# A change to a kernel

A Trainium2 kernel in Tile for eight cores. Each change is traced through the code before it is run; then its result is given, and at the end why.

## The inputs

From the reference program:

~~~python
D_MODEL = 1024
BATCH = 1
SEQ = 1024
DEPTH = 2
N_AB_LAYERS = (DEPTH + 1) // 2
N_C_LAYERS = DEPTH // 2
RG_WIDTH = D_MODEL
RG_BLOCKS = 8
RG_BLOCK_DIM = RG_WIDTH // RG_BLOCKS
RG_CONV = 4
RG_C = 8.0
HG_WIDTH = D_MODEL
HG_HEAD_DIM = 128
HG_HEADS = HG_WIDTH // HG_HEAD_DIM
HG_CHUNK = 64
AB_IN_WIDTH = 2 * RG_WIDTH + 4 * HG_WIDTH
AB_MIX_WIDTH = RG_WIDTH + HG_WIDTH
AB_SPLITS = [RG_WIDTH, 2 * RG_WIDTH, 2 * RG_WIDTH + HG_WIDTH,
             2 * RG_WIDTH + 2 * HG_WIDTH, 2 * RG_WIDTH + 3 * HG_WIDTH]
RW_WIDTH = 2 * D_MODEL
RW_HEAD_DIM = 64
RW_HEADS = RW_WIDTH // RW_HEAD_DIM
RW_LORA = 64
RMS_EPS = 1e-6
GN_EPS = 64e-5
kernel_name = "hybrid_rglru_hgrn2_rwkv7_trunk"
_first_inputs = setup_float32
_narrow_inputs = setup_float32
~~~

The reference program's inputs, by name, type and shape, before any split over the cores:

~~~text
x: bfloat16 [1, 1024, 1024]
ab_norm_g: bfloat16 [1, 1024]
ab_w_in: bfloat16 [1, 1024, 6144]
rg_conv_w: bfloat16 [1, 4, 1024]
rg_conv_b: bfloat16 [1, 1024]
rg_w_a: bfloat16 [1, 8, 128, 128]
rg_b_a: bfloat16 [1, 1024]
rg_w_x: bfloat16 [1, 8, 128, 128]
rg_b_x: bfloat16 [1, 1024]
rg_lambda: bfloat16 [1, 1024]
hg_lb_logits: bfloat16 [2, 1024]
hg_norm_g: bfloat16 [1, 128]
ab_w_out: bfloat16 [1, 2048, 1024]
c_norm_g: bfloat16 [1, 1024]
c_mu: bfloat16 [1, 6, 1024]
c_w_r: bfloat16 [1, 1024, 2048]
c_w_k: bfloat16 [1, 1024, 2048]
c_w_v: bfloat16 [1, 1024, 2048]
c_w_g: bfloat16 [1, 1024, 2048]
c_w0: bfloat16 [1, 2048]
c_w1: bfloat16 [1, 1024, 64]
c_w2: bfloat16 [1, 64, 2048]
c_a0: bfloat16 [1, 2048]
c_a1: bfloat16 [1, 1024, 64]
c_a2: bfloat16 [1, 64, 2048]
c_k_k: bfloat16 [1, 2048]
c_k_a: bfloat16 [1, 2048]
c_r_k: bfloat16 [1, 32, 64]
c_lnx_g: bfloat16 [1, 2048]
c_lnx_b: bfloat16 [1, 2048]
c_w_o: bfloat16 [1, 2048, 1024]
final_g: bfloat16 [1024]
~~~

## The kernel

This version passes the check below. Parts that the changes do not touch are left out, as marked.

~~~python
import math
from contextlib import ExitStack
from concourse import bass, mybir
from concourse import masks as cmasks
from concourse.libnrt import (
    TRN2_NUM_CORES_PER_NODE,
    PhysicalAddress,
    get_dma_mask_from_physical,
    logical_to_physical_core_id,
)
BF = mybir.dt.bfloat16
F32 = mybir.dt.float32
AF = mybir.ActivationFunctionType
OP = mybir.AluOpType
G8 = [list(range(8))]
AX = ("core_a", "core_b", "hbm")
W = 130
NEG = -math.exp(-0.5)
SLOTS = [1, 2, 4, 3, 5, 6, 7]
def input_shard_spec():
    return {
        "rg_conv_w": (None, None, AX),
# ... lines 23 to 43 left out
PA = [
# ... lines 45 to 52 left out
PB = [
# ... lines 54 to 84 left out
def flat_rows(ap, n):
    nd = len(ap.shape)
    f = ap[tuple(slice(None) for _ in range(nd))].flatten()
    return f.rearrange("(r f) -> r f", r=n)
def kernel(tc, ins, outs):
    nc = tc.nc
    V, S, P, T = nc.vector, nc.scalar, nc.gpsimd, nc.tensor
    pid = nc.partition_id()
    E = mybir.EngineType
    CORE3 = {E.Activation, E.DVE, E.PE, E.Pool}
    def mm(out, lhsT, rhs, start=True, stop=True):
        T.matmul(out, lhsT, rhs, start=start, stop=stop, skip_group_check=True)
    def act(out, in_, func, bias=None, scale=1.0, accum_out=None):
        kw = {}
        if bias is not None:
            kw["bias"] = bias
        if accum_out is not None:
            kw["accum_out"] = accum_out
        S.activation(out, in_, func, scale=scale, **kw)
    def ln_exp():
        S.preload_act_table_set("natural_log_exp_and_others")
    def exp_tanh():
        S.preload_act_table_set("exp_and_others")
    def warm(ps, src, n):
        for _ in range(n):
            mm(ps, ident[:], src)
    def flat(x):
        return x.rearrange("p a b -> p (a b)")
    def blk(x):
        return x.rearrange("p (c t) -> p c t", c=8)
    def blk4(x):
        return x.rearrange("p (c t) -> p c t", c=4)
    def a2a(out, in_, pattern, after=None):
        with tc.collective(replica_groups=G8, shared_outs=[out], sems=1) as cc:
            (recv,) = cc.sems
            inc = cc.remote_dma_broadcast_einops(out, in_, remote_sem=recv, **pattern)
            if after is not None:
                after()
            cc.wait_inc(recv, inc, acquire=[out])
    AG = dict(repeat="R p a f -> S p a R f")
    H = [slice(0, 512), slice(512, 1024)]
    HB = [slice(0, 4), slice(4, 8)]
    st_all = ExitStack()
    with st_all:
# ... lines 129 to 135 left out
        ident = cp.tile([128, 128], BF, name="ident")
        prowA = cp.tile([128, 128], BF, name="prowA")
        prowB = cp.tile([128, 128], BF, name="prowB")
        eps = cp.tile([128, 6], F32, name="eps")
        wrk = [wp.tile([128, 8, 256], BF, name=f"wrk{i}") for i in range(3)]
        wrk.append(wg_.tile([128, 8, 256], BF, name="wrk3"))
        lora1 = hp.tile([128, 8, 128], BF, name="lora1")
        lora2 = wp.tile([128, 256], BF, name="lora2")
        wab = wp.tile([128, 2, 128], BF, name="wab")
        wout = wop.tile([128, 16, 1024], BF, name="wout")
        xown = hp.tile([128, 1024], BF, name="xown")
        xh = hp.tile([8, 1024], BF, name="xh")
        esel = hp.tile([8, W], BF, name="esel")
        ish = hp.tile([128, W], BF, name="ish")
        yg = hp.tile([128, 2, 8, W], BF, name="yg")
        DM = hp.tile([128, 32, 128], BF, name="DM")
        DI = {2: 0, 1: 8, 4: 16, 0: 24}
        hT = rp.tile([128, 8, W], BF, name="hT")
        lT = rp.tile([128, 8, 128], BF, name="lT")
        xig = rp.tile([128, 8, 128], BF, name="xig")
        GG = [rp.tile([128, 8], F32, name=f"GG{p}") for p in range(2)]
        hc = rp.tile([128, 16], F32, name="hc")
        m2 = cp.tile([128, 256], BF, name="m2")
        mL = cp.tile([128, 128], BF, name="mL")
        ones = cp.tile([128, 128], BF, name="ones")
        obd = cp.tile([128, 128], BF, name="obd")
        obdh = cp.tile([128, 128], BF, name="obdh")
        cbd = cp.tile([128, 128], BF, name="cbd")
        bdm = cp.tile([128, 2, 128], BF, name="bdm")
        idp = cp.tile([128, 64], BF, name="idp")
        esrc = cp.tile([8, 9], BF, name="esrc")
        PC = {}
# ... lines 168 to 172 left out
        pcols = [cp.tile([128, npar[s_]], F32, name=f"pcol{s_}") for s_ in range(2)]
        def col(name, i=0, n=1):
            s_, o = PC[name]
            return pcols[s_][:, o + i : o + i + n]
        def diag(out, cols, n):
            P.affine_select(
                out=out,
                in_=cols.unsqueeze(2).broadcast_to([128, n, 128]),
                compare_op=OP.is_equal,
                fill=0.0,
                base=0,
                pattern=[[0, n], [-1, 128]],
                channel_multiplier=1,
            )
        lwstk, hpstk = ExitStack(), ExitStack()
        hph = hpstk.enter_context(tc.psum_pool(name="hph", bufs=1))
        with lwstk:
            lw = lwstk.enter_context(tc.sbuf_pool(name="l1w", bufs=1))
            win = [lw.tile([128, 8, 128], BF, name=f"win{j}") for j in range(6)]
            xnT = lw.tile([128, 8, 8, 128], BF, name="xnT")
            def ldw(j):
                nc.sync.dma_start(
                    out=win[j][:],
                    in_=ins["ab_w_in"][0, :, bass.ds(pid * 128 + j * 1024, 128)].rearrange("(k p) f -> p k f", p=128),
                )
# ... lines 198 to 201 left out
            ):
                gbc = xp.tile([128, 1024], BF, name="gbc")
                xn = xp.tile([128, 1024], BF, name="xn")
                xo = xp.tile([128, 8, 128], BF, name="xo")
# ... lines 206 to 230 left out
                ss = xp.tile([128, 1], F32, name="ss")
                rs = xp.tile([128, 1], F32, name="rs")
                junk = xp.tile([128, 1024], BF, name="junk")
# ... lines 234 to 236 left out
                tps = [xps.tile([128, 4, 128], BF, name="xps") for _ in range(2)]
# ... lines 238 to 243 left out
                wps = xps.tile([128, 512], F32, name="wps")
# ... lines 245 to 247 left out
                def later():
                    P.memset(win[1][0:1, 0, 0:1], 0.0)
# ... lines 250 to 277 left out
            hps = [hph.tile([128, 3, W], F32, name=f"hps{i}") for i in range(3)]
            def hview(d):
                return hps[d // 3][:, d % 3, :]
            def hmix(c):
                for d in range(8):
                    for R_ in range(8):
                        mm(hview(d), wout[:, c * 8 + R_, d * 128 : d * 128 + 128], yg[:, c, R_, :], start=False, stop=(R_ == 7 and c == 1))
            with (
                tc.sbuf_pool(name="l1", bufs=1) as lp,
                tc.psum_pool(name="pp", bufs=5) as pp,
                tc.manual_schedule(engines=CORE3),
            ):
                def pt(shape=None, dt=F32):
                    return pp.tile(shape or [128, 512], dt, name="pp")
# ... lines 292 to 294 left out
                dg = lp.tile([128, 4, 128], BF, name="dg")
                diag(dg[:], col("rg_conv_w", 0, 4), 4)
                sc = lp.tile([128, 16], F32, name="sc")
# ... lines 298 to 304 left out
                act(sc[:, 7:8], sc[:, 6:7], AF.Tanh, scale=0.5)
                V.tensor_tensor(sc[:, 3:4], sc[:, 1:2], sc[:, 2:3], OP.add)
                V.tensor_scalar(sc[:, 4:5], sc[:, 3:4], -4.0, None, OP.mult)
                V.tensor_scalar(sc[:, 11:12], col("rg_b_a"), 0.5, None, OP.mult)
                V.tensor_scalar(sc[:, 12:13], col("rg_b_x"), 0.5, None, OP.mult)
                V.tensor_scalar(sc[:, 13:14], col("hg_norm_g"), 0.5, None, OP.mult)
                V.tensor_scalar(sc[:, 7:8], sc[:, 7:8], 0.5, 0.5, OP.mult, OP.add)
                V.tensor_scalar(sc[:, 8:9], sc[:, 7:8], -0.5, 0.5, OP.mult, OP.add)
                V.tensor_scalar(sc[:, 9:10], sc[:, 8:9], -1.0, None, OP.mult)
                V.tensor_tensor(sc[:, 10:11], sc[:, 7:8], sc[:, 8:9], OP.add)
                def proj(j, n):
                    ps = pt()
                    for k in range(8):
                        mm(ps[:], win[j][:, k, :], flat(xnT[:, k])[:, H[n]], start=(k == 0), stop=(k == 7))
                    return ps
# ... lines 320 to 323 left out
                thf = lp.tile([128, 1024], F32, name="thf")
# ... lines 325 to 327 left out
                lf = lp.tile([128, 1024], F32, name="lf")
                ln_exp()
                act(lf[:], thf[:], AF.Ln, scale=sc[:, 8:9], bias=sc[:, 10:11])
                xa = lp.tile([128, 1028], BF, name="xa")
                P.memset(xa[:, 0:4], 0.0)
                ys = lp.tile([128, 2, 8, W], BF, name="ys")
                P.memset(ys[:, :, :, 0:2], 0.0)
                st = lp.tile([128, 8, 128], BF, name="st")
                P.memset(st[:, 0, :], 0.0)
                kf = lp.tile([128, 1024], F32, name="kf")
                cum = lp.tile([128, 1024], F32, name="cum")
                V.tensor_scalar(kf[:], thf[:], sc[:, 9:10], sc[:, 8:9], OP.mult, OP.add)
                ps = proj(0, 0)
                V.tensor_copy(xa[:, 4:516], ps[:])
                V.tensor_tensor_scan(cum[:], ones[:, 0:1].broadcast_to([128, 1024]), lf[:], 0.0, OP.mult, OP.add)
                ps = proj(0, 1)
                V.tensor_copy(xa[:, 516:1028], ps[:])
# ... lines 345 to 351 left out
                sga = lp.tile([128, 1024], BF, name="sga")
                sgb = lp.tile([128, 1024], BF, name="sgb")
                def silu(dst, n, ps):
                    sg = lp.tile([128, 512], F32, name="sg", tag="sgrr", bufs=2)
                    act(sg[:], ps[:], AF.Tanh, scale=0.5)
                    V.scalar_tensor_tensor(dst[:, H[n]], sg[:], 1.0, ps[:], OP.add, OP.mult)
                xc = lp.tile([128, 1024], BF, name="xc")
                for n in range(2):
                    ps = pt()
                    for j in range(4):
                        mm(ps[:], dg[:, j, :], xa[:, 1 + j + 512 * n : 1 + j + 512 * n + 512], start=(j == 0), stop=(j == 3))
                    V.tensor_scalar(xc[:, H[n]], ps[:], col("rg_conv_b"), None, OP.add)
                cumn = lp.tile([128, 8, 128], F32, name="cumn")
                cb = blk(cum[:])
                V.tensor_tensor(cumn[:], cb, cb[:, :, 63:64].broadcast_to([128, 8, 128]), OP.subtract)
                gg = lp.tile([128, 8], F32, name="gg")
# ... lines 368 to 370 left out
                thr = lp.tile([128, 1024], F32, name="thr")
                thi = lp.tile([128, 1024], BF, name="thi")
# ... lines 373 to 379 left out
                ep = lp.tile([128, 8, 128], F32, name="ep")
                en = lp.tile([128, 8, 128], F32, name="en")
                tl = lp.tile([128, 1024], F32, name="tl")
                a = lp.tile([128, 1024], F32, name="a", tag="cum")
                asq = lp.tile([128, 1024], F32, name="asq", tag="lf")
                gx = lp.tile([128, 1024], F32, name="gx", tag="thf")
                V.scalar_tensor_tensor(gx[:], thi[:], 1.0, xc[:], OP.add, OP.mult)
                act(tl[:], thr[:], AF.Tanh, scale=sc[:, 4:5], bias=sc[:, 4:5])
                ln_exp()
                act(en[:], cumn[:], AF.Exp, scale=-1.0)
                act(gg[:, 0:7], gg[:, 0:7], AF.Exp)
                ki = lp.tile([128, 8, 128], BF, name="ki")
                ke = lp.tile([128, 7, 128], BF, name="ke")
# ... lines 393 to 395 left out
                qd = lp.tile([128, 8, 128], BF, name="qd")
# ... lines 397 to 400 left out
                act(asq[:], a[:], AF.Square)
                V.scalar_tensor_tensor(asq[:], asq[:], 1.0, tl[:], OP.add, OP.mult)
                act(asq[:], asq[:], AF.Ln, scale=-1.0, bias=eps[:, 3:4])
                act(asq[:], asq[:], AF.Exp, scale=0.5, bias=eps[:, 4:5])
                vn = lp.tile([128, 8, 128], BF, name="vn")
# ... lines 406 to 412 left out
                ken = lp.tile([128, 7, 128], BF, name="ken")
# ... lines 414 to 418 left out
                sT = lp.tile([128, 8, 128], BF, name="sT")
# ... lines 420 to 426 left out
                hsf = lp.tile([128, 1024], F32, name="hsf", tag="lf")
                V.tensor_tensor_scan(hsf[:], a[:], gx[:], 0.0, OP.mult, OP.add)
                for c4 in range(2):
                    ps = pt([128, 4, 128])
# ... lines 431 to 434 left out
                    for c in range(4):
                        cc = c4 * 4 + c
                        if cc < 7:
                            V.scalar_tensor_tensor(st[:, cc + 1, :], st[:, cc, :], gg[:, cc : cc + 1], ps[:, c, :], OP.mult, OP.add)
                V.scalar_tensor_tensor(ys[:, 0, :, 2:W], blk(hsf[:]), 0.5, blk(sga[:]), OP.mult, OP.mult)
                V.tensor_copy(ys[:, 0, 1:8, 1:2], ys[:, 0, 0:7, W - 1 : W])
# ... lines 441 to 455 left out
                for c4 in range(2):
                    o2 = lp.tile([128, 512], BF, name="o2", bufs=2)
# ... lines 458 to 460 left out
                    rr = lp.tile([128, 512], F32, name="rr", bufs=2)
# ... lines 462 to 465 left out
                for c4 in range(2):
                    t_ = lp.tile([128, 512], F32, name="t", tag="sgrr", bufs=2)
# ... lines 468 to 481 left out
        lo = hq.tile([128, 128], BF, name="lo")
        xi = {i: hq.tile([128, 8, 128], BF, name=f"xi{i}") for i in (3, 0, 2, 1, 4)}
        xi[5] = xig
        vstk, tstk = ExitStack(), ExitStack()
        XV = {}
        with tc.psum_pool(name="ph", bufs=1) as ph, tc.manual_schedule(engines=CORE3):
            V.scalar_tensor_tensor(cbd[:], obd[:], -1.0 / 64, ident[:], OP.mult, OP.add)
            for p in range(2):
                V.tensor_scalar(hc[:, p : p + 1], col("c_w0", p), 0.5, None, OP.mult)
                V.tensor_scalar(hc[:, 2 + p : 3 + p], col("c_a0", p), 0.5, None, OP.mult)
                V.tensor_scalar(hc[:, 4 + p : 5 + p], col("c_k_a", p), 0.5, None, OP.mult)
                V.tensor_scalar(hc[:, 6 + p : 7 + p], col("c_k_a", p), -0.5, 1.0, OP.mult, OP.add)
                V.tensor_scalar(hc[:, 8 + p : 9 + p], col("c_lnx_g", p), 0.5, None, OP.mult)
                V.tensor_scalar(hc[:, 10 + p : 11 + p], col("c_lnx_b", p), 0.5, None, OP.mult)
            sps = ph.tile([128, 256], F32, name="sps")
            h2 = hq.tile([128, 8, W], BF, name="h2")
# ... lines 498 to 503 left out
            wps2 = ph.tile([128, 4, 128], F32, name="lerp", bufs=3)
            warm(flat(wps2[:]), wout[:, 0, 0:512], 10)
            rsb = hq.tile([128, W], F32, name="rsb")
# ... lines 507 to 509 left out
            u = hq.tile([128, 8, W], BF, name="u")
            dl = hq.tile([128, 8, 128], BF, name="dl")
# ... lines 512 to 515 left out
            def lerp(i, ns=(0, 1)):
                for n in ns:
                    ps = ph.tile([128, 4, 128], F32, name="lerp", bufs=3)
                    for d4 in range(4):
                        d = 4 * n + d4
                        mm(ps[:, d4, :], ident[:], u[:, d, 2:130], start=(d4 == 0), stop=False)
                        mm(ps[:, d4, :], DM[:, DI[i] + d, :], dl[:, d, :], start=False, stop=True)
                    (S.copy if n == 0 else V.tensor_copy)(xi[i][:, HB[n]], ps[:])
            def lerpv(i):
                for d in range(8):
                    V.scalar_tensor_tensor(xi[i][:, d, :], dl[:, d, :], col("c_mu", i * 8 + d), u[:, d, 2:130], OP.mult, OP.add)
            ostk.close()
            vp = vstk.enter_context(tc.sbuf_pool(name="l2v", bufs=1))
# ... lines 529 to 531 left out
            XV[2] = vpb.tile([128, 8, 8, 128], BF, name="xv2")
            XV[0] = vp.tile([128, 8, 8, 128], BF, name="xv0")
            XV[3] = vp.tile([128, 8, 8, 128], BF, name="xv3")
            with tc.collective(replica_groups=G8, shared_outs=[XV[2][:], lT[:], XV[0][:], XV[3][:]], sems=5) as cc:
                incs = {}
                def send(i, out, in_, pattern):
                    incs[i] = cc.remote_dma_broadcast_einops(out, in_, remote_sem=cc.sems[i], **pattern)
                def recv(i, out):
                    cc.wait_inc(cc.sems[i], incs[i], acquire=[out])
# ... lines 541 to 569 left out
        XV[5] = vgp.tile([128, 8, 8, 128], BF, name="xv5")
        el = st_all.enter_context(tc.sbuf_pool(name="el", bufs=1, side="right", reuse_waits="tile"))
        gate = el.tile([128, 2, 1024], BF, name="gate")
        rk = el.tile([128, 2, 1024], BF, name="rk")
        AR = [el.tile([128, 8, 2, 128], BF, name=f"AR{p}") for p in range(2)]
        NB = [el.tile([128, 8, 128], BF, name=f"NB{p}") for p in range(2)]
        KI = [el.tile([128, 8, 128], BF, name=f"KI{p}") for p in range(2)]
        bonv = rk
        VP = el.tile([128, 8, 2, 3, 64], BF, name="VP")
# ... lines 579 to 582 left out
        def proj2(ps, wi, p, xv, n):
            for k in range(8):
                mm(ps[:], wrk[wi][:, k, p * 128 : p * 128 + 128], flat(xv[:, k])[:, H[n]], start=(k == 0), stop=(k == 7))
        def pt2():
            return pp.tile([128, 512], F32, name="pp2")
        def both(name, shape):
            return {(n, p): (tpb if n == 0 else tp).tile(shape, BF, name=f"{name}{n}{p}") for n in range(2) for p in range(2)}
# ... lines 590 to 595 left out
        def kmm(n, p, ks):
            if ks[0] == 0:
                kps[(n, p)] = pt2()
            ps = kps[(n, p)]
            for k in ks:
                mm(ps[:], wrk[0][:, k, p * 128 : p * 128 + 128], flat(XV[2][:, k])[:, H[n]], start=(k == 0), stop=(k == 7))
        def kcopy(n, p):
            S.copy(kr[n, p][:], kps[(n, p)][:])
        def kev(n, p):
            V.tensor_scalar(kk0[n, p][:], kr[n, p][:], col("c_k_k", p), None, OP.mult)
            ksq = tp.tile([128, 512], BF, name="ksq", bufs=2)
            V.tensor_tensor(ksq[:], kk0[n, p][:], kk0[n, p][:], OP.mult)
            return ksq
        def rinv(n, p, ps):
            rl = tp.tile([128, 512], F32, name="rl", bufs=1)
            act(rl[:], ps, AF.Ln)
            act(ri[n, p][:], rl[:], AF.Exp, scale=-0.5)
# ... lines 613 to 615 left out
        def lora_w():
            for p in range(2):
                t_ = tp.tile([128, 1025], F32, name="th", bufs=2)
                V.memset(t_[:, 0:1], 0.0)
                for n in range(2):
                    ps = pt2()
                    mm(ps[:], lora2[0:64, p * 128 : p * 128 + 128], lTf[0:64, H[n]])
                    act(t_[:, 1 + 512 * n : 513 + 512 * n], ps[:], AF.Tanh, bias=hc[:, p : p + 1], scale=0.5)
                th.append(t_)
        def lora_a():
            for n in range(2):
                for p in range(2):
                    ps = pt2()
                    mm(ps[:], lora2[64:128, p * 128 : p * 128 + 128], lTf[64:128, H[n]])
                    act(tha[n, p][:], ps[:], AF.Tanh, bias=hc[:, 2 + p : 3 + p], scale=0.5)
        def wpart(n, p):
            cum = th[p]
            o_ = 512 * n
            g_ = slice(0, 3) if n == 0 else slice(3, 7)
            g1 = slice(1, 4) if n == 0 else slice(4, 8)
            d_ = {}
            def fa():
                V.tensor_tensor_scan(
                    cum[:, o_ + 1 : o_ + 513],
                    ones[:, 0:1].broadcast_to([128, 512]),
                    cum[:, o_ + 1 : o_ + 513],
                    0.0 if n == 0 else cum[:, 512:513],
                    OP.add,
                    OP.add,
                )
            def fb():
                cb = blk4(cum[:, o_ : o_ + 512])
                mid = cb[:, :, 64:65]
                cn = tp.tile([128, 4, 129], F32, name="cn", bufs=2)
                V.tensor_tensor(cn[:, :, 0:128], cb, mid.broadcast_to([128, 4, 128]), OP.subtract)
                V.tensor_tensor(cn[:, :, 128:129], blk4(cum[:, o_ + 1 : o_ + 513])[:, :, 127:128], mid, OP.subtract)
                ca = blk(cum[:, 0:1024])
                V.tensor_tensor(GG[p][:, g_].unsqueeze(2), ca[:, g1, 64:65], ca[:, g_, 64:65], OP.subtract)
                d_["cn"] = cn
            def fc():
                cn = d_["cn"]
                act(Wp[n, p][:], cn[:], AF.Exp, scale=0.5 * NEG)
                act(Wn[n, p][:], cn[:, :, 1:129], AF.Exp, scale=-0.5 * NEG)
                act(GG[p][:, g_], GG[p][:, g_], AF.Exp, scale=0.5 * NEG)
            return [fa, fb, fc]
        def kpart(n, p):
            hn = H[n]
            d_ = {}
            def f1():
                kk = tp.tile([128, 512], BF, name="kk", bufs=1)
                V.scalar_tensor_tensor(kk[:], ri[n, p][:], 1e12, kk0[n, p][:], OP.min, OP.mult)
                d_["kk"] = kk
            def f2():
                kk = d_["kk"]
                nb = tp.tile([128, 512], BF, name="nb", bufs=1)
                V.tensor_scalar(nb[:], tha[n, p][:], -0.5, -0.5, OP.mult, OP.add)
                V.tensor_tensor(nb[:], nb[:], kk[:], OP.mult)
                V.tensor_tensor(NB[p][:, HB[n]], blk4(nb[:]), Wn[n, p][:], OP.mult)
                V.tensor_tensor(AR[p][:, HB[n], 0, :], blk4(kk[:]), Wp[n, p][:, :, 0:128], OP.mult)
            def f3():
                kaf = tp.tile([128, 512], BF, name="kaf", bufs=2)
                V.tensor_scalar(kaf[:], tha[n, p][:], hc[:, 4 + p : 5 + p], hc[:, 6 + p : 7 + p], OP.mult, OP.add)
                V.tensor_tensor(kaf[:], kr[n, p][:], kaf[:], OP.mult)
                V.tensor_tensor(KI[p][:, HB[n]], blk4(kaf[:]), Wn[n, p][:], OP.mult)
                d_["kaf"] = kaf
            def f4():
                V.tensor_tensor(rk[:, p, hn], rk[:, p, hn], d_["kaf"][:], OP.mult)
            return [f1, f2, f3, f4]
        def vpart(ps, c):
            for j in range(2):
                for k in range(8):
                    mm(ps[:, j, :], XV[3][:, k, c + j, :], wrk[2][:, k, :], start=(j == 0 and k == 0), stop=(k == 7))
            for j in range(2):
                S.copy(VP[:, c + j, :, 0:3:2, :], ps[:, j, :].rearrange("p (a h v) -> p a h v", a=2, h=2))
        def run(fs_):
            for f in fs_:
                f()
        for p in range(2):
# ... lines 694 to 724 left out
        for c in (0, 2):
            vpart(pp.tile([128, 2, 256], F32, name="pp2"), c)
# ... lines 727 to 729 left out
        oT = wo2.tile([128, 2, 8, 128], BF, name="oT")
        yT = wo2.tile([128, 2, 1024], BF, name="yT")
        NPQ = 3
        PQ = [[wo2.tile([128, 2, 2, 128], BF, name=f"PQ{i}{h}") for h in range(2)] for i in range(NPQ)]
# ... lines 734 to 736 left out
        St = wo2.tile([128, 2, 2, 128], BF, name="St")
        P.memset(St[:, 0], 0.0)
        late = {}
        def load_late():
# ... lines 741 to 743 left out
            wo = wo3.tile([128, 16, 1024], BF, name="wo")
# ... lines 745 to 749 left out
            fgb = wo3.tile([128, 1024], BF, name="fgb")
            nc.sync.dma_start(out=fgb[:], in_=ins["final_g"][:].unsqueeze(0).broadcast_to([128, 1024]))
            og = wo3.tile([128, 2, 8, 128], BF, name="og")
            fin = wo3.tile([128, 8, 1024], BF, name="fin_")
# ... lines 754 to 759 left out
        ):
            B = [dict() for _ in range(8)]
# ... lines 762 to 765 left out
            def mm(out, lhsT, rhs, start=True, stop=True):
                n_ = 1
                for d_ in rhs.shape[1:]:
                    n_ *= d_
                clk[0] += 0.65 * n_ * rhs.shape[0] / 128
                T.matmul(out, lhsT, rhs, start=start, stop=stop, skip_group_check=True)
            def pick(n):
                ca, cd = 50 + n * 0.84, 65 + n * 1.04
                load[:] = [max(l_, clk[0]) for l_ in load]
                if load[0] + ca <= load[1] + cd:
                    load[0] += ca
                    return 0
                load[1] += cd
                return 1
            def ev(out, in_, n):
                (S.copy if pick(n) == 0 else V.tensor_copy)(out, in_)
            def dve(n):
                load[1] = max(load[1], clk[0]) + 65 + n * 1.04
            def hs(h):
                return slice(h * 64, h * 64 + 64)
            def vwin(c, p, h):
                return VP[:, c, p, h : h + 2, :].rearrange("p a b -> p (a b)")
            def pre(c):
                b = B[c]
                def s12(h, which):
                    def f():
                        key = "M1" if which == 0 else "M2"
                        if key not in b:
                            b[key] = ck.tile([128, 2, 2, 256], BF, name=key, bufs=6)
                        src = NB if which == 0 else KI
                        s = psp.tile([128, 2, 256], F32, name="ps")
                        for p in range(2):
                            mm(s[:, p, :], src[p][hs(h), c, :], AR[p][hs(h), c].rearrange("p a b -> p (a b)"), start=(p == 0))
                        dst = b[key][:, :, h]
                        if pick(512) == 0:
                            S.copy(dst, s[:])
                            P.affine_select(
                                out=dst.rearrange("p a (q t) -> p a q t", q=2),
                                in_=dst.rearrange("p a (q t) -> p a q t", q=2),
                                compare_op=OP.is_ge,
                                fill=0.0,
                                base=-1,
                                pattern=[[0, 2], [1, 2], [1, 128]],
                                channel_multiplier=-1,
                            )
                        else:
                            V.tensor_tensor(dst, s[:], m2b, OP.mult)
                    return f
                def s3(h):
                    def f():
                        if "X" not in b:
                            b["X"] = ck.tile([128, 2, 2, 128], BF, name="X", bufs=5)
                        s = psp.tile([128, 2, 128], F32, name="ps")
                        for p in range(2):
                            mm(s[:, p, :], AR[p][hs(h), c, 0, :], NB[p][hs(h), c, :], start=(p == 0))
                        V.tensor_tensor(b["X"][:, :, h], s[:], mLb, OP.mult)
                        dve(256)
                    return f
                def dgf():
                    b["dg"] = ck.tile([128, 2, 128], BF, name="dg", bufs=5)
                    for p in range(2):
                        diag(b["dg"][:, p : p + 1, :], GG[p][:, c : c + 1], 1)
                def bkf():
                    b["BK"] = ck.tile([128, 2, 2, 128], BF, name="BK", bufs=5)
                    s = psp.tile([128, 2, 2, 128], F32, name="ps")
                    for p in range(2):
                        mm(s[:, p, 0, :], NB[p][:, c, :], b["dg"][:, p, :], start=(p == 0))
                        mm(s[:, p, 1, :], KI[p][:, c, :], b["dg"][:, p, :], start=False)
                    ev(b["BK"][:], s[:], 512)
                return [s12(0, 0), s3(0), s12(1, 0), s3(1), s12(0, 1), s12(1, 1)], ([bkf] if c < 7 else []), dgf
            GB = [(p, h, b_, slice(64 * b_, 64 * b_ + 64)) for p in range(2) for h in range(2) for b_ in range(2)]
            def xq(b, p, h, r):
                return b["SQ"][r, 0, 2 * p + h, :] if "SQ" in b else b["X"][r, p, h, r]
            def xtq(b, p, h, r):
                return b["SQ"][r, 1, 2 * p + h, :] if "SQ" in b else b["M1"][r, p, h, r]
            def level_a(c, lev):
                b = B[c]
                if lev < 5:
                    s = psp.tile([128, 2, 4, 64], F32, name="ps")
                    for p, h, b_, r in GB:
                        mm(s[r, 0, 2 * p + h, :], xtq(b, p, h, r), xq(b, p, h, r), start=(p == 0 and h == 0))
                    if lev < 4:
                        for p, h, b_, r in GB:
                            mm(s[r, 1, 2 * p + h, :], xq(b, p, h, r), xtq(b, p, h, r), start=False)
                    SQ = ck.tile([128, 2, 4, 64], BF, name="SQ", bufs=8)
# ... lines 851 to 855 left out
                elif lev == 5:
                    R = psp.tile([128, 2, 2, 128], F32, name="ps")
# ... lines 858 to 862 left out
                    b["Rs"] = ck.tile([128, 2, 2, 128], BF, name="Rs", bufs=4)
                    ev(b["Rs"][:], R[:], 512)
                else:
                    top, bot = slice(0, 64), slice(64, 128)
                    L, Rs = b["TT"], b["Rs"]
                    Y = psp.tile([128, 2, 2, 128], F32, name="ps")
                    G = psp.tile([128, 4, 64], F32, name="ps")
# ... lines 870 to 877 left out
            def level_b(c, lev):
                b = B[c]
                if lev < 6:
                    if lev == 0:
                        b["T"] = prp.tile([128, 4, 64], F32, name="T")
                    T_ = b["T"]
                    for p, h, b_, r in GB:
                        if lev == 0:
                            mm(T_[r, 2 * p + h, :], ident[r, r], idp[r, :], start=(p == 0 and h == 0), stop=False)
                        mm(T_[r, 2 * p + h, :], xq(b, p, h, r), idp[r, :] if lev == 0 else b["TT"][r, 2 * p + h, :], start=False, stop=(lev == 5))
                    TT = ck.tile([128, 4, 64], BF, name="TT", bufs=8)
                    ev(TT[:], T_[:], 256)
                    b["TT"] = TT
                    if lev < 5:
                        b["SQ"] = b["SQn"]
                else:
                    L, Rs, Y = b["TT"], b["Rs"], b["Y"]
                    bot = slice(64, 128)
                    for p in range(2):
                        for h in range(2):
                            mm(Y[bot, p, h, :], L[:, 2 * p + h, :], Rs[:, p, h, :], start=(p == 0 and h == 0))
                    pq_ = PQ[c % NPQ]
                    b["PQ"] = pq_
                    for h in range(2):
                        ev(pq_[h][:, :, :, h * 64 : h * 64 + 64], Y[:, :, h].rearrange("p a (b d) -> p a b d", b=2), 256)
            def post(c):
                b = B[c]
                def zf():
                    pq_ = b["PQ"]
                    z = psp.tile([128, 2, 128], F32, name="ps")
                    for p in range(2):
                        for h in range(2):
                            mm(z[:, p, :], pq_[h][:, p, 0, :], b["M1"][:, p, h, 128:256], start=(h == 0), stop=(h == 1))
                    b["Z"] = ck.tile([128, 2, 128], BF, name="Z")
                    for p in range(2):
                        V.tensor_tensor(b["Z"][:, p], z[:, p], AR[p][:, c, 1, :], OP.add)
                        dve(128)
                def mf():
                    pq_ = b["PQ"]
                    mt = psp.tile([128, 2, 128], F32, name="ps")
                    for p in range(2):
                        for h in range(2):
                            mm(mt[:, p, h * 64 : h * 64 + 64], pq_[h][:, p, 0, :], b["BK"][:, p, 0, h * 64 : h * 64 + 64], start=(p == 0 and h == 0), stop=True)
                    b["MT"] = ck.tile([128, 2, 128], BF, name="MT")
                    V.tensor_tensor(b["MT"][:], mt[:], b["dg"][:], OP.add)
                    dve(256)
                def sf():
                    pq_ = b["PQ"]
                    s_ = St[:, c % 2]
                    if c < 7:
                        sn = psp.tile([128, 2, 128], F32, name="ps")
                        for p in range(2):
                            for h in range(2):
                                mm(sn[:, p, hs(h)], b["BK"][:, p, 1, :], VP[:, c, p, 2 * h, :], start=(h == 0), stop=False)
                                mm(sn[:, p, hs(h)], b["BK"][:, p, 0, :], pq_[h][:, p, 1, hs(h)], start=False, stop=False)
                            mm(sn[:, p, :], b["MT"][:, p, :], s_[:, p, :], start=False, stop=True)
                        V.tensor_tensor(St[:, (c + 1) % 2], sn[:], bdm[:], OP.mult)
                        dve(256)
                def yf():
                    pq_ = b["PQ"]
                    s_ = St[:, c % 2]
                    y = psp.tile([128, 2, 128], F32, name="ps")
                    for p in range(2):
                        for h in range(2):
                            mm(y[:, p, :], vwin(c, p, h), b["M2"][:, p, h, 128:256], start=(h == 0), stop=False)
                            mm(y[:, p, :], pq_[h][:, p, 1, :], b["M1"][:, p, h, 128:256], start=False, stop=False)
                        mm(y[:, p, :], s_[:, p, :], b["Z"][:, p, :], start=False, stop=True)
                    ev(yT[:, :, c * 128 : c * 128 + 128], y[:], 256)
                return ([mf, zf, sf, yf]) if c < 7 else [zf, yf]
            def gpart(p, n):
                d_ = {}
                def f(j):
                    def g_():
                        if j == 0:
                            d_["ps"] = psp.tile([128, 512], F32, name="ps")
                        ps = d_["ps"]
                        for k in range(2 * j, 2 * j + 2):
                            mm(ps[:], wrk[3][:, k, p * 128 : p * 128 + 128], flat(XV[5][:, k])[:, H[n]], start=(k == 0), stop=(k == 7))
                        if j == 3:
                            sg = late["pool"].tile([128, 512], F32, name="sg", bufs=1)
                            act(sg[:], ps[:], AF.Tanh, scale=0.5)
                            load[0] += 478
                            V.scalar_tensor_tensor(gate[:, p, H[n]], sg[:], 1.0, ps[:], OP.add, OP.mult)
                            dve(512)
                    return g_
                return [f(j) for j in range(4)]
            def bonus(p, n):
                d_ = {}
                def fa():
                    vt_ps = psp.tile([128, 4, 128], F32, name="ps")
                    for c4 in range(4):
                        c = 4 * n + c4
                        mm(vt_ps[:, c4, :], vwin(c, p, 0), ident[:], start=(c4 == 0), stop=False)
                        mm(vt_ps[:, c4, :], vwin(c, p, 1), ident[:], start=False, stop=True)
                    d_["vt"] = late["pool"].tile([128, 512], BF, name="vt", bufs=2)
                    ev(d_["vt"][:], flat(vt_ps[:]), 512)
                def fb():
                    ps2 = psp.tile([128, 512], F32, name="ps")
                    mm(ps2[:], obdh[:], rk[:, p, H[n]])
                    V.tensor_tensor(bonv[:, p, H[n]], ps2[:], d_["vt"][:], OP.mult)
                    dve(512)
                return [fa, fb]
            def gn(c0, nc_):
                w_ = nc_ * 128
                sl = slice(c0 * 128, c0 * 128 + w_)
                d_ = {}
                def fa():
                    yc = psp.tile([128, 2, w_], F32, name="ps")
                    for p in range(2):
                        mm(yc[:, p, :], cbd[:], yT[:, p, sl], start=(p == 0))
                    y2 = late["pool"].tile([128, 2, w_], BF, name="y2", bufs=1)
                    act(y2[:], yc[:], AF.Square)
                    load[0] += 478
                    d_.update(yc=yc, y2=y2)
                def fb():
                    vs = psp.tile([128, 2 * w_], F32, name="ps")
                    mm(vs[:], obd[:], flat(d_["y2"][:]))
                    rl = late["pool"].tile([128, 2, w_], F32, name="rlg", bufs=1)
                    act(flat(rl[:]), vs[:], AF.Ln, scale=1.0 / 64, bias=eps[:, 1:2])
                    act(rl[:], rl[:], AF.Exp, scale=-0.5)
                    load[0] += 1000
                    d_["rl"] = rl
                def fc():
                    yn = late["pool"].tile([128, 2, w_], BF, name="yn", bufs=1)
                    V.tensor_tensor(yn[:], d_["yc"][:], d_["rl"][:], OP.mult)
                    dve(512)
                    d_["yn"] = yn
                def fd():
                    yn = d_["yn"]
                    for p in range(2):
                        V.tensor_scalar(yn[:, p], yn[:, p], hc[:, 8 + p : 9 + p], hc[:, 10 + p : 11 + p], OP.mult, OP.add)
                    load[1] += 500
                def fe():
                    yn = d_["yn"]
                    V.tensor_tensor(yn[:], yn[:], bonv[:, :, sl], OP.add)
                    load[1] += 400
                def ff():
                    yn = d_["yn"]
                    V.tensor_tensor(oT[:, :, c0 : c0 + nc_, :], yn[:].rearrange("p a (b c) -> p a b c", b=nc_), gate[:, :, sl].rearrange("p a (b c) -> p a b c", b=nc_), OP.mult)
                    load[1] += 400
                return [fa, fb, fc, fd, fe, ff]
            def gn_last(c):
                sl = slice(c * 128, c * 128 + 128)
                d_ = {}
                def fpre():
                    g1 = late["pool"].tile([128, 2, 128], BF, name="g1")
                    g2 = late["pool"].tile([128, 2, 128], BF, name="g2")
                    for p in range(2):
                        V.tensor_scalar(g1[:, p], gate[:, p, sl], hc[:, 8 + p : 9 + p], None, OP.mult)
                        V.tensor_scalar(g2[:, p], bonv[:, p, sl], hc[:, 10 + p : 11 + p], None, OP.add)
                    V.tensor_tensor(g2[:], g2[:], gate[:, :, sl], OP.mult)
                    d_.update(g1=g1, g2=g2)
                    load[1] += 900
                def fin():
                    yc = psp.tile([128, 2, 128], F32, name="ps")
                    for p in range(2):
                        mm(yc[:, p, :], cbd[:], yT[:, p, sl], start=(p == 0))
                    y2 = late["pool"].tile([128, 2, 128], BF, name="y2l")
                    act(y2[:], yc[:], AF.Square)
                    t0 = late["pool"].tile([128, 2, 128], F32, name="t0")
                    V.tensor_tensor(t0[:], yc[:], d_["g1"][:], OP.mult)
                    vs = psp.tile([128, 256], F32, name="ps")
                    mm(vs[:], obd[:], flat(y2[:]))
                    rl = late["pool"].tile([128, 2, 128], F32, name="rll")
                    act(flat(rl[:]), vs[:], AF.Ln, scale=1.0 / 64, bias=eps[:, 1:2])
                    act(rl[:], rl[:], AF.Exp, scale=-0.5)
                    V.tensor_tensor(t0[:], t0[:], rl[:], OP.mult)
                    V.tensor_tensor(oT[:, :, c], t0[:], d_["g2"][:], OP.add)
                return fpre, fin
            start = [0, 2, 4, 6, 9, 11, 13, 15]
            queue = []
            def put(fs_, step):
                queue.extend((step * 6, f) for f in fs_)
            pres = [pre(c) for c in range(8)]
            def dummy(n):
                wps = psp.tile([128, 512], F32, name="ps")
                warm(wps[:], wrk[1][:, 0:2, :].rearrange("p a b -> p (a b)"), n)
            dummy(3)
            for f in pres[0][0]:
                f()
            for f in pres[1][0]:
                f()
            def vlate(c):
                d_ = {}
                def f(j):
                    def g_():
                        if j == 0:
                            d_["ps"] = psp.tile([128, 2, 256], F32, name="ps")
                        ps = d_["ps"]
                        for k in range(4 * (j % 2), 4 * (j % 2) + 4):
                            mm(ps[:, j // 2, :], XV[3][:, k, c + j // 2, :], wrk[2][:, k, :], start=(j == 0 and k == 0), stop=(k == 7))
                        if j == 3:
                            for i in range(2):
                                S.copy(VP[:, c + i, :, 0:3:2, :], ps[:, i, :].rearrange("p (a h v) -> p a h v", a=2, h=2))
                                load[0] += 264
                    return g_
                return [f(j) for j in range(4)]
            def dl_(f, ns_a, ns_d):
                def g_():
                    load[0] += ns_a
                    load[1] += ns_d
                    f()
                return g_
            def kpre(p):
                d_ = {}
                def fa():
                    d_["ksq"] = kev(1, p)
                def fb():
                    ps = psp.tile([128, 512], F32, name="ps")
                    mm(ps[:], obd[:], d_["ksq"][:])
                    rinv(1, p, ps[:])
                return [dl_(fa, 0, 600), dl_(fb, 1000, 0)]
            kp = [[dl_(f, 0, w_) for f, w_ in zip(kpart(1, p), (600, 1200, 1000, 335))] for p in range(2)]
            kr_ = [kpre(p) for p in range(2)]
            ww = [[dl_(f, a_, b_) for f, a_, b_ in zip(wpart(1, p), (0, 0, 1100), (1180, 800, 0))] for p in range(2)]
            for c in range(3):
                pres[c][2]()
            p2, p3 = pres[2][0], pres[3][0]
            put([ww[0][0], p2[0], ww[0][1], p2[1], kr_[0][0], p2[2], ww[0][2], p2[3], ww[1][0], p2[4], p2[5], kr_[1][0]], start[2] - 1)
            put([ww[1][1]] + pres[0][1] + [ww[1][2]] + pres[1][1] + p3 + [kr_[0][1], kr_[1][1]], start[3] - 1)
            def rlate(p):
                d_ = {}
                def f(j):
                    def g_():
                        if j == 0:
                            d_["ps"] = psp.tile([128, 512], F32, name="ps")
                        ps = d_["ps"]
                        for k in range(2 * j, 2 * j + 2):
                            mm(ps[:], wrk[1][:, k, p * 128 : p * 128 + 128], flat(XV[0][:, k])[:, H[1]], start=(k == 0), stop=(k == 7))
                        if j == 3:
                            act(rk[:, p, H[1]], ps[:], AF.Copy, scale=col("c_r_k", p))
                            V.tensor_tensor(AR[p][:, HB[1], 1, :], blk4(ps[:]), Wp[1, p][:, :, 1:129], OP.mult)
                            load[0] += 571
                            dve(512)
                    return g_
                return [f(j) for j in range(4)]
            def inter(a_, b_):
                n_ = [((i + 0.5) / len(x), k, f) for k, x in enumerate((a_, b_)) for i, f in enumerate(x)]
                return [f for _, _, f in sorted(n_, key=lambda t: t[:2])]
            rl0, rl1 = rlate(0), rlate(1)
            put(inter(kp[0][0:2] + kp[1][0:2] + kp[0][2:3] + kp[1][2:3], vlate(4) + rl0), start[4] - 2)
            put(rl1[0:2] + [kp[0][3], pres[3][2]] + rl1[2:4] + [kp[1][3], pres[4][2]], start[4] - 2)
            put(pres[4][0] + pres[2][1], start[4] - 1)
            put(inter(vlate(6), [pres[5][2]] + pres[5][0] + pres[3][1]), start[5] - 1)
            gs = gpart(0, 0) + gpart(1, 0) + gpart(0, 1) + gpart(1, 1)
            put([load_late, exp_tanh] + inter(gs, pres[4][1] + [pres[6][2]] + pres[6][0]) + [ln_exp], start[6] - 1)
            gl = gn_last(7)
            ba, bb = bonus(0, 0), bonus(1, 0)
            put([ba[0], bb[0], pres[5][1][0], ba[1], bb[1], lambda: enable(0)], start[7] - 1)
            put(pres[7][0], start[7] - 1)
            bc, bd = bonus(0, 1), bonus(1, 1)
            put([bc[0], bd[0], pres[6][1][0], bc[1], bd[1], lambda: enable(1), gl[0]], start[7] + 2)
            nstep = start[7] + 7
            done = [0]
            q1 = []
            last1 = [-99]
            posted, enabled = set(), set()
            groups = [(0, 2), (2, 2), (4, 2), (6, 1)]
            def try_gn():
                while groups:
                    c0, n_ = groups[0]
                    if (c0 + n_ - 1) in posted and (c0 // 4) in enabled:
                        groups.pop(0)
                        q1.extend(zip((1, 3, 3, 1, 1, 1), gn(c0, n_)))
                    else:
                        return
            def enable(n):
                enabled.add(n)
                try_gn()
            def pop(pos):
                if q1 and pos - last1[0] >= q1[0][0]:
                    last1[0] = pos
                    q1.pop(0)[1]()
                cnt, best = 0, 0
                for dl_, _ in queue:
                    cnt += 1
                    left = max(1, dl_ - pos)
                    best = max(best, -(-cnt // left))
                for _ in range(best):
                    if queue:
                        queue.pop(0)[1]()
            for step in range(nstep):
                act_c = [c for c in range(8) if start[c] <= step < start[c] + 7]
                pos = step * 6
                for c in act_c:
                    level_a(c, step - start[c])
                    if step < start[c] + 6:
                        level_b(c, step - start[c])
                for i in range(max(3, len(act_c))):
                    pop(pos + 2 * i)
                    pop(pos + 2 * i + 1)
                for c in act_c:
                    if step == start[c] + 6:
                        level_b(c, 6)
                        fs_ = post(c)
                        q1.extend(zip((1, 1, 2, 1) if c < 7 else (1, 2), fs_))
                        posted.add(c)
                        try_gn()
            for _, f in queue:
                f()
            for _, f in q1:
                f()
            assert not groups
            gl[1]()
        wo, fgb, og = late["wo"], late["fgb"], late["og"]
        fin_ = late["fin"]
        a2a(og[:], oT[:], dict(rearrange="R p c S f -> S p c R f"))
        with (
            tc.psum_pool(name="po", bufs=1) as po,
            tc.sbuf_pool(name="fin", bufs=1) as fp,
            tc.manual_schedule(engines=CORE3),
        ):
            fo = [po.tile([128, 512], F32, name=f"fo{n}") for n in range(2)]
            fs = fp.tile([128, 2], F32, name="fs")
            mine = fp.tile([128, 1024], BF, name="mine")
            for n in range(2):
                for d in range(4):
                    mm(fo[n][:, d * 128 : d * 128 + 128], hT[:, n * 4 + d, 2:W], ident[:], start=(d == 0), stop=False)
            wps = po.tile([128, 512], F32, name="wps")
            warm(wps[:], yT[:, 0, 512:1024], 20)
            for n in range(2):
                for R in range(8):
                    for p in range(2):
                        mm(fo[n][:], og[:, p, R, :], wo[:, 2 * R + p, H[n]], start=False, stop=(R == 7 and p == 1))
                jk = fp.tile([128, 512], BF, name="jk", bufs=2)
                act(jk[:], fo[n][:], AF.Square, accum_out=fs[:, n : n + 1])
            f1 = fp.tile([128, 1], F32, name="f1")
            V.tensor_tensor(f1[:], fs[:, 0:1], fs[:, 1:2], OP.add)
            f2 = fp.tile([128, 1], F32, name="f2")
            act(f2[:], f1[:], AF.Ln, scale=1.0 / 1024, bias=eps[:, 0:1])
            act(f2[:], f2[:], AF.Exp, scale=-0.5)
            for n in range(2):
                V.scalar_tensor_tensor(mine[:, H[n]], fo[n][:], f2[:], fgb[:, H[n]], OP.mult, OP.mult)
            rows = outs[0][0].rearrange("(r p) f -> p r f", p=128)
            nc.sync.dma_start(out=rows[:, 0], in_=mine[:])
            gather0(tc, fin_, mine)
            with tc.If(pid == 0):
                for r in SLOTS:
                    nc.sync.dma_start(out=rows[:, r], in_=fin_[:, r])
~~~

## The check

Each version is built for the chip and then run in the instruction-level simulator with its race detector on. The run must end, and the outputs must be finite and agree with the reference within bounds. A version can fail by a data race, a semaphore race, a deadlock, NaN or inf, wrong values, a read of memory that it has not written, or a refusal by the build. The simulator fills memory that was never written with NaN and refuses most reads of bytes that still belong to an earlier tile. Tile gives a tile its slot at its first write; tiles of one tag take their slots in the order in which the code first writes them, while other ready work may be reordered; a deadlock over slots is found when the kernel is built.

## Change 1, to the kernel above

~~~diff
--- before.py
+++ after.py
@@ -1130,7 +1130,8 @@
             nstep = start[7] + 7
             done = [0]
             q1 = []
-            last1 = [-99]
+            last1 = [-99, -99]
+            q2 = []
             posted, enabled = set(), set()
             groups = [(0, 2), (2, 2), (4, 2), (6, 1)]
             def try_gn():
@@ -1138,7 +1139,7 @@
                     c0, n_ = groups[0]
                     if (c0 + n_ - 1) in posted and (c0 // 4) in enabled:
                         groups.pop(0)
-                        q1.extend(zip((1, 3, 3, 1, 1, 1), gn(c0, n_)))
+                        q2.extend(zip((1, 3, 3, 1, 1, 1), gn(c0, n_)))
                     else:
                         return
             def enable(n):
@@ -1148,6 +1149,9 @@
                 if q1 and pos - last1[0] >= q1[0][0]:
                     last1[0] = pos
                     q1.pop(0)[1]()
+                elif q2 and pos - last1[1] >= q2[0][0]:
+                    last1[1] = pos
+                    q2.pop(0)[1]()
                 cnt, best = 0, 0
                 for dl_, _ in queue:
                     cnt += 1
@@ -1175,7 +1179,7 @@
                         try_gn()
             for _, f in queue:
                 f()
-            for _, f in q1:
+            for _, f in q1 + q2:
                 f()
             assert not groups
             gl[1]()
~~~

### Trace

1. The diff, in order.
- `last1 = [-99, -99]` and `q2 = []`: host-side Python lists, a second spacing clock and a second queue.
- `try_gn` puts the six `gn` closures into `q2` instead of `q1`. These touch `psp` tag `ps`, `late["pool"]` tags `y2`, `rlg`, `yn`, and read `yT`, `bonv`, `gate`, and write `oT`.
- `pop` gains `elif q2 and pos - last1[1] >= q2[0][0]`.
- The final drain runs `q1 + q2`.
No shape or operand is altered; emission order changes.

2. What did the single queue order? `post(c)` ends with `yf`, whose `ev(yT[:, :, c * 128 : c * 128 + 128], y[:], 256)` is the printed write of that slice of `yT`. `gn.fa` reads it: `mm(yc[:, p, :], cbd[:], yT[:, p, sl], start=(p == 0))`. `posted.add(c)` runs right after `q1.extend(...)`, so "posted" means queued, not emitted. Formerly `gn` stood behind `yf` in one FIFO. Now the question is whether a `q2` pop can come between `post(c)` being queued and its `yf`.

3. Spacing of a post. For c < 7 the gaps are (1, 1, 2, 1) for `mf, zf, sf, yf`. With `last1[0]` far behind, the first pop runs `mf`, the second `zf`. At the third, `sf` wants a gap of 2 and has 1, so the `if` is false and the `elif` runs although `q1` holds `sf, yf`. An open window therefore exists after each such post.

4. First group, (0, 2). It waits for `enable(0)`, put with deadline (15-1)*6 = 84. Twelve entries carry that deadline, `enable(0)` being the sixth; the entries before them are due at 72. It runs at about position 77, in step 12. Chunks 0 and 1 were queued after steps 6 and 8, so their `yf` is long emitted. This group closes on those dates.

5. Second group, (2, 2). Chunk 3 is queued after step 12 (start 6 + 6). Step 13: `mf` at 78, `zf` at 79, group 0 `fa` at 80, `sf` at 81, `yf` at 82, `fb` at 83. Step 14: `fc` 86, `fd` 87, `fe` 88, `ff` 89. Group 1's `fa` comes at 90, after chunk 3's `yf` at 82. It survives only because group 0 stands ahead of it.

6. Its remainder: step 15 has four active chunks (4, 5, 6, 7), hence eight pops, 90 to 97: `fb` 93, `fc` 96, `fd` 97. Chunk 4 is queued after step 15. Step 16: `mf` 96, `zf` 97, `fe` 98, `sf` 99, `yf` 100, `ff` 101. `q2` is empty in step 17.

7. Third group, (4, 2). `enable(1)` has deadline (15+2)*6 = 102; from that position `left` is 1, so everything due is popped, by step 17. Chunk 5 is queued after step 17 (11 + 6), and `try_gn` at once adds `gn(4, 2)` to the empty `q2`. Step 18: `mf` 108, `zf` 109. At 110 `sf` fails its gap, while `last1[1]` is 101, so `fa` is emitted. It reads `yT[:, p, 512:768]`. Columns 512:640 were written at 100; columns 640:768 belong to chunk 5, whose `yf` comes at 112.

8. Could the scheduler put `yf` first? Dependencies follow emission, so the later write of 640:768 is held behind the earlier read, not the reverse. The section also names PE and DVE in `tc.manual_schedule(engines=CORE3)`. No printed line writes those columns earlier; `yT` is a fresh `wo2` tile. The read meets unwritten or former bytes.

9. Last group, (6, 1): chunk 6 is queued after step 19. `gn(4, 2)` ends at 119. Step 20: `mf` 120, `zf` 121, `fa` 122, `yf` 124. The same fault recurs in columns 768:896.

10. Other places. `y2`, `rlg` and `yn` have bufs=1, but `q2` keeps groups serial. Does holding `yc` over an extra `sn` and `y` exhaust `psp`? Its bufs are in omitted lines, and `level_a` is partly omitted, so this remains unknown. The final drain puts `q1` before `q2`, which is sound. `load_late` is left out; `enable` follows it in `queue`.

11. Weighing: the early read in step 7 follows from fixed Python order, hence is certain on every schedule. If the bytes are fresh they hold NaN; if recycled they belong to an earlier tile. Either is a read before any write of this tile, met ahead of NaN at the output. A slot deadlock is only possible. The forecast is refusal on the read of `yT` columns 640:768.

Verdict before the run: it reads memory that it has not written, or goes out of bounds (chance of passing: 4 in 100).

### Result

The version read memory that it had not written, or went out of bounds.

~~~text
concourse.bass_interp.WorkerFailure: Worker process crashed during simulation: 1 (exit code 1), 2 (exit code 1), 3 (exit code 1), 4 (exit code 1), 5 (exit code 1), 6 (exit code 1), 7 (exit code 1), 8 (exit code 1)
Worker 1 raised RuntimeError: Attempt to read data for sbuf tensor yT_1293 (id: 155) accessed memory that's potentially conflicting with
- ken_574 (line 413, id: 82)
(The other workers' errors are in this exception's `raised`, and on stderr.)
~~~

## Trying a fix

Step 7 of the trace found it: `yT_1293` (id 155) is read by `fa` of `gn(4, 2)` at 110, while chunk 5's `yf` comes at 112. The columns are unwritten and, by the message, their bytes potentially conflict with the earlier tile `ken_574` (id 82). Step 9's group repeats it.

~~~diff
--- before.py
+++ after.py
@@ -1175,10 +1175,15 @@
                         level_b(c, 6)
                         fs_ = post(c)
+                        def last_post(f=fs_[-1], c=c):
+                            f()
+                            posted.add(c)
+                            try_gn()
+                        fs_[-1] = last_post
                         q1.extend(zip((1, 1, 2, 1) if c < 7 else (1, 2), fs_))
-                        posted.add(c)
-                        try_gn()
             for _, f in queue:
                 f()
-            for _, f in q1 + q2:
+            for _, f in q1:
+                f()
+            for _, f in q2:
                 f()
             assert not groups
~~~

A chunk now counts as posted only once its `yf` is emitted, so `gn(4, 2)` starts at 113 and `gn(6, 1)` at 127. Two drain loops also catch groups queued while `q1` empties. The `q1` dates stay as they were. The last `yc` is now held across chunk 7's `z` and `y`; with the buffer count of `psp` left out, a shortage of slots is the remaining, small risk. Chance of passing: 90 in 100.

The patched version passed the check.

The run confirms the cure, though not on a chip: each `gn` group waits for its last chunk's `yf`. `gn(4, 2)`'s `fa` moves from 110 to 113 and `gn(6, 1)`'s from 122 to 127, and `q2` still fills gaps in `q1`. The slot risk did not show. By those dates no group joins during the drain, so splitting the drain loop is a safeguard that no run tested alone.

## Why change 1 failed

The rule is from the code plus the check's stated refusal of another tile's bytes: a read must be emitted after the write that it needs. Where a consumer moves to a second queue and nothing else keeps it behind its producer, its readiness flag must be set when the producer is emitted, not when it is queued. Before the change the one FIFO kept `gn` behind `yf`, although `posted.add(c)` ran early. A chip would read whatever bytes lay there before, by the message possibly those of `ken`, and normalise garbage (not run).

The trace in hindsight. The forecast was right. Step 7 decided it: pops at 108, 109, 110 and 112 recount correctly, as does step 9 (122 against 124).

Steps 4 to 6 give wrong positions, because they miss that step 6 of the schedule also has four active chunks (0 to 3) and hence eight pops. `enable(0)` runs at 75, not 77; group 0's `fa` comes at 76, not 80; group 1's `fa` comes at 87, not 90, and its `ff` at 96, not 101, so `last1[1]` in step 7 is 96.

Their conclusions stand: group 1's `fa` at 87 still follows chunk 3's `yf` at 82, and `q2` is empty in step 17 of the schedule. `enable(1)` actually runs at 87, within step 7's "by step 17".

The message settles step 11's either/or: the bytes still counted as an earlier tile's. Step 11's "before any write of this tile" is too wide: the columns of chunks 0 to 4 had been written, and of the columns read only those of chunk 5 had not. Step 10 calls `load_late` left out, but only part of its body is. The simulation started, so step 10's doubt about `psp` slots did not become a build deadlock in this version, nor in the patched version. That step rested on left-out lines. The patched version also removes the recurrence that step 9 named, since `last_post` wraps the last closure of every chunk.

To carry over. When deferred closures move from one FIFO to a second queue, check whether the readiness flag is set when the producer is queued or when it is emitted, and run the pop positions by hand for a gap in which the consumer overtakes its producer.
